# A change to a kernel

A Trainium2 kernel in raw Bass. Each change is traced through the code before it is run; then its result is given, and at the end why.

## The inputs

From the reference program:

~~~python
D_MODEL = 1024
BATCH = 1
SEQ = 512
DEPTH = 1
CHUNK = 64
QBLK = 128
A_QBLK = CHUNK
HEAD_DIM = 64
A_HEADS = 8
A_DIM = A_HEADS * HEAD_DIM
IDX_HEADS = 8
IDX_DIM = 64
TOPK_MAX = 256
B_HEADS = 8
B_DIM = B_HEADS * HEAD_DIM
C_HEADS = 4
C_HEAD_DIM = 128
C_DIM = C_HEADS * C_HEAD_DIM
N_MEM = 256
N_BRANCH = 3
D_FF = ((8 * D_MODEL // 3 + 255) // 256) * 256
REL_BUCKETS = 32
REL_MAX_DIST = 128
EPS = 1e-6
SPLIT_SIZES = (A_DIM, A_DIM, A_DIM, IDX_HEADS * IDX_DIM, IDX_DIM, IDX_HEADS,
               B_DIM, B_DIM, B_DIM, C_DIM, N_BRANCH * D_MODEL)
N_IN = sum(SPLIT_SIZES)
DEPTH_2 = 2
N_A = DEPTH_2 // 2
N_B = DEPTH_2 - N_A
PLE_DIM = 256
ROPE_THETA = 10000.0
A_HEADS_2 = 4
A_DQK = 128
A_DV = 256
A_QK = A_HEADS_2 * A_DQK
A_VW = A_HEADS_2 * A_DV
A_CONV = 4
A_CHUNK = 64
A_COLS = 2 * A_QK + 3 * A_VW + 2 * A_HEADS_2
B_KV_HEADS = 4
B_HD = 128
DILATED_GROUPS = ((128, 1), (512, 4), (2048, 16))
B_GROUPS = len(DILATED_GROUPS)
B_QW = B_GROUPS * B_KV_HEADS * B_HD
def setup_inputs(seed=0):
    out = dict(first_inputs(seed))
    for name, value in second_inputs(seed + 1).items():
        if name != "x":
            out[name + "_2"] = value
    return out
def setup_inputs(seed=0):
    import zlib
    import numpy as np
    out = dict(_drawn_inputs(seed))
    spreads = {}
    factors = {'b_gate': 8.0,
     'g_mem': 8.0,
     'g_mix_post': 3.319,
     'g_ffn_pre': 3.147,
     'g_ffn_post': 4.719,
     'hnorm_a_2': 3.598,
     'norm_kv_2': 8.0,
     'knorm_2': 8.0,
     'norm_b_2': 8.0,
     'qnorm_b_2': 8.0,
     'ple_norm_2': 7.307}
    for name, (base, spread) in spreads.items():
        noise = np.random.default_rng([zlib.crc32(name.encode()), seed]).standard_normal(out[name].shape)
        drawn = base * np.exp(spread * noise) if base else spread * noise
        out[name] = __import__('jax').numpy.asarray(drawn.astype(out[name].dtype))
    for name, factor in factors.items():
        out[name] = (out[name] * factor).astype(out[name].dtype)
    return out
~~~

## The kernel

This version passes the check below. Parts that the changes do not touch are left out, as marked.

~~~python
from contextlib import ExitStack
import math
import numpy as np
import concourse.bass as bass
from concourse import mybir
F32 = mybir.dt.float32
F32R = mybir.dt.float32r
ALU = mybir.AluOpType
ACT = mybir.ActivationFunctionType
AX_X = mybir.AxisListType.X
ds = bass.ds
P = 128
S = 512
NT = S // P
D = 1024
KD = D // P
SLAB = 2048
HALF = 512
# ... lines 19 to 22 left out
EPS = 1e-6
# ... lines 24 to 30 left out
STAGES = [("mk", 2), ("mv", 2), ("cq", 2), ("ik", 1), ("iq", 2), ("aqk", 4), ("av", 2), ("bqk", 4),
          ("bv", 2), ("gate", 24), ("wout", 4), ("ffn_in", NF), ("ffn_out", NF // 2),
# ... lines 33 to 39 stand in the diff
    g = a = v = 0
    for name, n in STAGES:
        BASE[name], EV_A[name], EV_V[name] = g, a, v
        da, dv = SHARES.get(name, (n, n))
# ... lines 44 to 48 left out
TR = {}
_n = 0
for _name, _k in TRANSPOSES:
    TR[_name] = _n
# ... lines 53 to 65 left out
V_GAIN = {n: 8 * i for i, n in enumerate(["x", "mem", "ffn", "a2", "kv3", "b3", "g0", "g1"])}
# ... lines 67 to 72 left out
def constants():
# ... lines 74 to 89 left out
    rope = np.stack([np.cos(ang), np.sin(ang)], 1).astype(np.float32)
# ... lines 91 to 96 left out
    pick = np.zeros((4, 4, P), np.float32)
    for h in range(4):
# ... lines 99 to 104 stand in the diff
BESIDE_A, RATE_A = [("bqk", s) for s in range(4)], 2
def slabs_begun(beside, rate, step):
# ... lines 107 to 113 left out
def over_slabs(eng, stage, body, first=0, count=None, unroll=2):
# ... lines 115 to 126 left out
def _program(nc, A, ctx):
    SB0 = 16512
    ARENA = 115
    def place(name, kib, words, dtype=F32, parts=P):
        return nc.alloc_sbuf_tensor_at(name, [parts, words], dtype, offset=SB0 + int(kib * 1024))
    def arena(name, kib, words, dtype=F32, parts=P):
        return place(name, ARENA + kib, words, dtype, parts)
    def sem(name):
        return ctx.enter_context(nc.semaphore(name))
# ... lines 136 to 140 left out
    h_hi = place("h_hi", 64, KD * S, F32R)
    h_lo = place("h_lo", 80, KD * S, F32R)
    sq = place("sq", 96, len(SQ) * P)
    dil = place("dil", 99.5, 1280)
    rope = place("rope", 104.5, NT * 128)
    pick = place("pick", 106.5, 4 * P)
    gain_row = place("gain_row", 108.5, D)
# ... lines 148 to 168 left out
    head_ss = small("head_ss", 16)
    head_ms = small("head_ms", 16)
    head_rs = small("head_rs", 16)
    top8 = small("top8", 24)
    def const(name):
        return sq[:, SQ[name] * P:(SQ[name] + 1) * P]
    ROW = NT * D
# ... lines 176 to 195 left out
    aqkT = arena("aqkT", 32, 8 * S)
    ya_hi, ya_lo = arena("ya_hi", 32, 4 * S, F32R), arena("ya_lo", 40, 4 * S, F32R)
    av = arena("av", 58, NT * HALF)
# ... lines 199 to 203 left out
    prob = [arena(f"prob{a}", 82 + 2 * a, S) for a in range(4)]
    probT = [place(f"probT{a}", 99.5 + 2 * a, S) for a in range(2)]
# ... lines 206 to 215 left out
    o2, z2 = arena("o2", 33, ROW), arena("z2", 49, ROW)
# ... lines 217 to 224 left out
    p_rows = place("p_rows", 64, NT * 256)
    pT_hi, pT_lo = place("pT_hi", 68, 2 * S, F32R), place("pT_lo", 72, 2 * S, F32R)
    k3, v3 = arena("k3", 16, NT * HALF), arena("v3", 24, NT * HALF)
    k3T, z3T = arena("k3T", 32, 4 * S), arena("z3T", 40, 4 * S)
# ... lines 229 to 240 stand in the diff
    ld_vec, ld_const = sem("ld_vec"), sem("ld_const")
    ld_x, ld_mem = [sem("ld_x0"), sem("ld_x1")], [sem("ld_mem0"), sem("ld_mem1")]
    ld_onehot, bias_out, ld_bias, ld_gain, ld_p = (sem(n) for n in ("ld_onehot", "bias_out", "ld_bias", "ld_gain", "ld_p"))
    ld_gates, ld_late = sem("ld_gates"), sem("ld_late")
    slab_in = [sem("slab_in0"), sem("slab_in1")]
    hi_made, lo_made, slab_used = sem("hi_made"), sem("lo_made"), sem("slab_used")
    ev_a, ev_v = sem("emptied_by_scalar"), sem("emptied_by_vector")
    raw_init = sem("raw_init")
    t_done, t_hi, t_lo = sem("transposed"), sem("transposed_hi"), sem("transposed_lo")
    n_sq, n_ms, n_rs, n_xs = sem("norm_sumsq"), sem("norm_meansq"), sem("norm_rstd"), sem("norm_scaled")
    r_tile, r_cols, tile_done = sem("resid_tile_updated"), sem("resid_cols_updated"), sem("whole_tile_done")
    chain_v, chain_a = sem("vector_chain"), sem("scalar_chain")
    col_made, bias_mm, bias_row_made = sem("col_made"), sem("bias_mm"), sem("bias_row_made")
    x_mm, x_relu, x_acc = sem("index_mm"), sem("index_relu"), sem("index_acc")
    at_log, at_neg, at_exp, at_norm = sem("logits"), sem("logits_negated"), sem("exponents"), sem("probs")
    at_tr, at_trc, at_out, at_hi, at_lo = (sem(n) for n in ("probs_T", "probs_T_copied", "attn_out", "attn_hi", "attn_lo"))
    selected = sem("selected")
    sums_made, st_sl = sem("sums_constants"), sem("stick_sp_lo")
    at_y = sem("attn_bank_read")
    mask_made, offset_made = sem("masks_made"), sem("offset_made")
    st_z, st_ln, st_sp, st_r, st_a, st_am, st_pv, st_hi, st_lo = (sem(n) for n in (
        "stick_z", "stick_ln", "stick_sp", "stick_r", "stick_a", "stick_masked", "stick_pv", "stick_hi", "stick_lo"))
    cv, cv_sig = sem("conv_done"), sem("conv_sig")
    merge_step, ffn_step = sem("merge_step"), sem("ffn_step")
    lo_merged, lo_ffn, cv_mul = sem("merged_lo_made"), sem("ffn_lo_made"), sem("conv_first_silu")
    iw_T, iw_made = sem("index_weights_T"), sem("index_weights")
    m_abs, m_rows, m_colT, m_cols = (sem(n) for n in ("gate_rows_ln", "gate_rows", "gate_cols_T", "gate_cols"))
# ... lines 268 to 274 stand in the diff
    def wait_tile(eng, stage, t, c=0):
        if t < NT - 1:
            eng.wait_ge(tile_done, (NT - 1) * (GROUP_NO[stage] + c) + t + 1)
        else:
            eng.wait_ge(slab_used, BASE[stage] + COUNT[stage] // GROUPS[stage] * (c + 1))
# ... lines 280 to 294 left out
        def load(stage, pieces, first=0, count=None, unroll=2):
# ... lines 296 to 302 left out
        def columns(w, c0, rows=D, width=256):
# ... lines 304 to 334 left out
        for rows, v in ((slice(V_CONV, V_CONV + 16), A["conv_a_2"][0:2]), (slice(V_CONV + 16, V_HEAD), A["conv_a_2"][2:4])):
# ... lines 336 to 388 left out
    def _(pool):
        pool.memset(half_neg[:], -0.5).then_inc(raw_init, 1)
        def split_lo(g0, g1):
            def one(g, slot):
                pool.wait_ge(hi_made, g + 1)
                pool.tensor_tensor(slot_of(w_lo, slot), slot_of(raw, slot), slot_of(w_hi, slot).bitcast(F32),
                                   ALU.subtract).then_inc(lo_made, 1)
            n = g1 - g0
            if n >= 4:
                with pool.Fori(0, n // 2) as i:
                    for s in range(2):
                        one(g0 + s + 2 * i, (g0 + s) % 2)
                if n % 2:
                    one(g1 - 1, (g1 - 1) % 2)
            else:
                for g in range(g0, g1):
                    one(g, g % 2)
# ... lines 406 to 431 left out
        split_lo(0, BASE["mk"] + 2)
        root("x")
        pool.wait_ge(n_xs, SCALED["x"] + NT)
        split_lo(BASE["mk"] + 2, BASE["bqk"] + 1)
# ... lines 436 to 442 stand in the diff
            pool.tensor_tensor(offset[u % 2][:, 0:n], bias[:, h * S:(h + 1) * S][:, 0:n][:, ::-1], masks[:, ROW_AT[t]:ROW_AT[t] + n],
                               ALU.add).then_inc(offset_made, 1)
# ... lines 445 to 471 left out
        root("kv3")
        def rope_root(n):
            pool.wait_ge(rp_ms, n + 1)
# ... lines 475 to 487 stand in the diff
    def _(pe):
        def mm(out, lhsT, rhs, start, stop, **kw):
            return pe.matmul(out, lhsT, rhs, start=start, stop=stop, **kw)
# ... lines 491 to 494 left out
        def transposes(name, rows, tiles, tok_tiles=NT, first=0):
            scaled = SCALED.get(name)
            for k in range(first, first + tiles):
                n = TR[name] + k
                if n >= 4:
                    pe.wait_ge(t_lo, n - 3)
                if name == "y2":
                    pe.wait_ge(m_y, k // 2 + 1)
                for t in range(tok_tiles):
                    if k == 0 and scaled is not None:
                        pe.wait_ge(n_xs, scaled + t + 1)
                    ins = pe.transpose(banks[:, 4 + n % 4, t * P:(t + 1) * P], rows(t)[:, k * P:(k + 1) * P], const("ident"))
                ins.then_inc(t_done, 1)
        def wait_slab(stage, i, s, j, unroll=2):
# ... lines 509 to 516 left out
        def transposed_ahead(name, rows, tok_tiles=NT, begun=False):
            def ready(k):
# ... lines 519 to 532 left out
        def gemm_T(stage, x_hi, x_lo, kt=KD, tok=S, first=0, count=None, after=None):
            def body(i, s, j, ready=None):
# ... lines 535 to 537 left out
                for b in range(2):
                    for k in range(kt):
                        if b == 0 and ready is not None:
                            ready(k)
                        ins = mm3(banks[:, 2 * slot + b, 0:tok], hi[:, k, b * P:(b + 1) * P], lo[:, k, b * P:(b + 1) * P],
# ... lines 543 to 555 stand in the diff
                        at_ = slice(k * S + t * P, k * S + (t + 1) * P)
                        ins = mm3(banks[:, 4 * half + t, :], x_hi[:, at_], x_lo[:, at_], hi[:, k % 4, :], lo[:, k % 4, :], k == 0, k == kt - 1)
                    if s == per - 1 and t < NT - 1:
                        ins.then_inc(tile_done, 1)
                ins.then_inc(slab_used, 1)
        def wait_emptied(a, v):
            pe.wait_ge(ev_a, a)
            pe.wait_ge(ev_v, v)
        def gemm_rows(stage, x_hi, x_lo, kt=KD, tok=S, width=256, first=0, count=None, after=None, between=None):
# ... lines 565 to 595 left out
        def attn_logits(u, make):
            if u >= 2:
                pe.wait_ge(at_neg, u - 1)
            make(u).then_inc(at_log, 1)
        def attn_transposes(u, src, ntiles):
            pe.wait_ge(at_norm, u + 1)
            if u >= 1:
                pe.wait_ge(at_trc, u)
            for kt in range(ntiles):
                ins = pe.transpose(banks[:, 6, kt * P:(kt + 1) * P], src[:, kt * P:(kt + 1) * P], const("ident"))
            ins.then_inc(at_tr, 1)
# ... lines 607 to 620 left out
        U_C, U_A, U_D = 0, 16, 48
        for step in range(16 + LAG_OUT):
# ... lines 623 to 649 left out
        for t in range(1, NT):
            for h in range(8):
# ... lines 652 to 655 left out
                rows = slice(64 * (h % 2), 64 * (h % 2) + 64)
                mm(banks[:, 4 + n % 4, 0:(t + 1) * P], iqT[rows, (h // 2) * S + t * P:(h // 2) * S + (t + 1) * P],
                   ikT[rows, 0:(t + 1) * P], True, True).then_inc(x_mm, 1)
                n += 1
        gemm_T("aqk", h_hi, h_lo, first=1, count=3)
        gemm_rows("av", h_hi, h_lo)
# ... lines 662 to 689 stand in the diff
            slot = wait_slab("gate", i, s, s + 6 * i, 6)
            hi, lo = (slot_of(w, slot, 12 * P).rearrange("p (k c) -> p k c", k=12) for w in (w_hi, w_lo))
# ... lines 692 to 696 left out
            ins.then_inc(slab_used, 1)
        def stick_tiles(h):
            return [flat[:, stick_at(h) + TILE_AT[kt]:stick_at(h) + TILE_AT[kt] + TILE_N[kt]] for kt in range(NT)]
        def stick_z_mm(h):
            rows = slice(64 * (h % 2), 64 * (h % 2) + 64)
# ... lines 702 to 721 left out
        for step in range(1, 8 + 2):
# ... lines 723 to 753 left out
        def gemm_whole(stage, x_hi, x_lo, ready=None):
            n = COUNT[stage]
            for s in range(n):
                slot = wait_slab(stage, 0, s, s)
                hi, lo = (slot_of(w, slot).rearrange("p (q d) -> p q d", q=2) for w in (w_hi, w_lo))
                for q, t in [(q, t) for q in range(2) for t in range(NT)] if s < n - 1 else [(q, t) for t in range(NT) for q in range(2)]:
                    k = 2 * s + q
                    if ready is not None and t == 0:
                        ready(k)
                    at_ = slice(k * S + t * P, k * S + (t + 1) * P)
                    for half in range(2):
                        c = slice(half * 512, half * 512 + 512)
                        ins = mm3(banks[:, 2 * t + half, :], x_hi[:, at_], x_lo[:, at_], hi[:, q, c], lo[:, q, c],
                                  k == 0, k == 2 * n - 1)
                    if k == 2 * n - 1 and t < NT - 1:
                        ins.then_inc(tile_done, 1)
                ins.then_inc(slab_used, 1)
        gemm_whole("wout", merged_hi, merged_lo, lambda k: pe.wait_ge(lo_merged, k + 1))
        def body_ffn(i, s, j, ready=None):
# ... lines 773 to 783 left out
        def body_gt(i, s, j, ready=None):
# ... lines 785 to 812 left out
        for step in range(4 + 1):
# ... lines 814 to 835 left out
        pe.wait_ge(m_h, 16)
        pe.wait_ge(ld_p, 16)
# ... lines 838 to 887 stand in the diff
            for w in range(3):
                k0 = max(0, n - 256) if w == 0 else 0
                ins = mm(banks[:, 3 * (u % 2) + w, 0:n - k0], q3T[:, (4 * w + h) * S + t * P:(4 * w + h) * S + (t + 1) * P],
                         k3T[:, h * S + k0:h * S + n], True, True)
            return ins
        for step in range(16 + LAG_OUT):
# ... lines 894 to 898 left out
            if step >= LAG_OUT:
                u = U_D + step - LAG_OUT
                h, t = divmod(step - LAG_OUT, 4)
                pe.wait_ge(at_trc, u + 1)
                if t == 0:
                    pe.wait_ge(at_y, h)
                for kt in range(t + 1):
                    ins = mm(banks[:, 7, t * P:(t + 1) * P], v3[:, kt * HALF + h * P:kt * HALF + (h + 1) * P],
                             prob3T[u % 2][:, kt * P:(kt + 1) * P], kt == 0, kt == t)
                ins.then_inc(at_out, 1)
# ... lines 909 to 915 stand in the diff
        act.dma_start(onehot[:], A["c_onehot"]).then_inc(ld_onehot, 16)
        links = [0]
        def link(ins):
            links[0] += 1
            ins.then_inc(chain_a, 1)
            act.wait_ge(chain_a, links[0])
        def split_hi(i, stage, s, unroll=2):
            if BASE[stage] + s + 1 >= SLABS:
                return
            g, slot, turn = at(BASE[stage], i, s + 1, unroll)
            act.wait_ge(slab_in[slot], 32 * (turn + 1))
            if BASE[stage] + s + 1 >= 2:
                act.wait_ge(slab_used, g - 1)
            act.activation(slot_of(w_hi, slot), slot_of(raw, slot), ACT.Copy).then_inc(hi_made, 1)
        def each_slab(stage, empty, first=0, count=None, unroll=2, split_first=True):
# ... lines 931 to 942 left out
        def to_T(dst, tok=S, scale=1.0, shift=0):
# ... lines 944 to 946 left out
        def to_rows(dst, width, tiles=NT):
# ... lines 948 to 956 left out
        def sigmoid_rows(dst):
            rows = dst[:].rearrange("p (t d) -> p t d", d=D)
# ... lines 959 to 972 left out
        def split_group(stage, c, split_first=True):
            per = COUNT[stage] // WIDE[stage]
            for s in range(per * c, per * (c + 1)):
                if s or split_first:
                    split_hi(0, stage, s)
        def sigmoid_group(stage, c, half, dst):
            for t in range(NT):
# ... lines 980 to 987 stand in the diff
                act.wait_ge(t_done, n + 1)
                scale = 1.0 if gain is None else col[:, gain + k:gain + k + 1]
                act.activation(dst[:, k * tok:(k + 1) * tok], banks[:, 4 + n % 4, 0:tok], ACT.Copy, scale=scale).then_inc(t_hi, 1)
        def exponents(u, buf, n):
            act.wait_ge(at_neg, u + 1)
            act.activation(buf[:, 0:n], buf[:, 0:n], ACT.Exp, bias=negmax[:, word_of(u):word_of(u) + 1], scale=-1.0,
                           accum_out=total[:, word_of(u):word_of(u) + 1]).then_inc(at_exp, 1)
        def copy_probs(u, dst, n, tr=None):
            act.wait_ge(at_tr, u + 1)
            if u >= 2:
                act.wait_ge(at_out, u - 1)
            act.activation(dst[:, 0:n], banks[:, 6, 0:n], ACT.Copy).then_inc(at_trc, 1)
        U_C, U_A, U_D = 0, 16, 48
# ... lines 1001 to 1033 left out
        for step in range(16 + LAG_OUT):
# ... lines 1035 to 1046 left out
        for t in range(1, NT):
            for h in range(8):
# ... lines 1049 to 1051 left out
                act.activation(relu[:, (n % 2) * S:(n % 2) * S + (t + 1) * P], banks[:, 4 + n % 4, 0:(t + 1) * P], ACT.Relu,
                               scale=0.125).then_inc(x_relu, 1)
# ... lines 1054 to 1057 left out
        each_slab("aqk", to_T(aqkT, scale=0.125), 1, 1)
        each_slab("aqk", to_T(aqkT), 2, 2)
        each_slab("av", to_rows(av, HALF))
# ... lines 1061 to 1070 stand in the diff
                act.activation(ya_hi[:, pair * S:(pair + 1) * S], banks[:, 7, :], ACT.Copy).then_inc(at_hi, 1)
            beside(BESIDE_A, RATE_A, step, empty_a)
        each_slab("bv", to_rows(bv, HALF), 0, 1)
        split_hi(0, "bv", 1)
        act.preload_act_table_set("natural_log_exp_and_others")
        for step in range(8 + 2):
# ... lines 1077 to 1094 left out
            if step >= 2 and step % 2 == 1:
                pair = (step - 2) // 2
# ... lines 1097 to 1127 left out
                    act.wait_ge(r_tile, NT * (stage == "ffn_out") + step)
# ... lines 1129 to 1161 left out
        for c in range(2):
            split_group("v2", c)
            for t in (0, 2):
                wait_tile(act, "v2", t, c)
                act.activation(rows_v[:, t, 2 * c:2 * c + 2, 0:256], banks[:, 4 * (1 - c) + t, :].rearrange("p (h c) -> p h c", h=2),
                               ACT.Copy).then_inc(ev_a, 1)
        for c in range(2):
            split_group("o2", c)
            sigmoid_group("o2", c, 1 - c, o2)
# ... lines 1171 to 1176 stand in the diff
        for step in range(4 + 2):
            if step < 4:
# ... lines 1179 to 1199 left out
        def gated_addition(out_stage, g_name, gate_stage, plain_stage, cols_before, next_norm):
            for c in range(2):
                split_group(out_stage, c, out_stage == "wout3")
                for t in range(NT):
                    act.wait_ge(ev_v, EV_V[out_stage] + 4 * c + t + 1)
                    square_columns(g_name, c, t)
            split_hi(0, plain_stage, 0)
            for t in range(NT):
                wait_tile(act, plain_stage, t)
                ins = act.activation(ple_proj[:, t * D:t * D + 512], banks[:, 2 * t, :], ACT.Copy)
            ins.then_inc(ev_a, 1)
            split_hi(0, gate_stage, 0)
            transposed_hi(g_name, KD, V_GAIN[g_name], h_hi)
            for c in range(2):
                split_group(gate_stage, c, False)
                sigmoid_group(gate_stage, c, c, ple_gate)
                if next_norm is not None:
                    for t in range(NT):
                        act.wait_ge(r_cols, cols_before + 4 * c + t + 1)
                        square_columns(next_norm, c, t)
# ... lines 1220 to 1259 stand in the diff
                n = (step % 4 + 1) * P
                buf = prob3[u % 4]
                b = word_of(u)
                act.wait_ge(at_neg, u + 1)
# ... lines 1264 to 1266 left out
                act.activation(rest, rest, ACT.Exp, bias=negmax[:, b + 2:b + 3], scale=-1.0, accum_out=total[:, b + 1:b + 2]).then_inc(at_exp, 1)
# ... lines 1268 to 1272 left out
    def _(dve):
        links = [0]
        def link(ins):
            links[0] += 1
            ins.then_inc(chain_v, 1)
            dve.wait_ge(chain_v, links[0])
        def each_slab(stage, empty, first=0, count=None):
# ... lines 1280 to 1284 left out
        def to_T(dst, tok=S, scale=1.0):
# ... lines 1286 to 1288 left out
        def to_rows(dst, width, tiles=NT):
            rows = dst[:].rearrange("p (t d) -> p t d", d=width)
# ... lines 1291 to 1307 left out
                dve.wait_ge(n_sq, SQUARES[norm] + (8 if norm in ("g0", "kv3", "g1") else tiles))
# ... lines 1309 to 1314 left out
        def scaled_rows(norm, root_no, src, dst, tiles=NT):
# ... lines 1316 to 1318 left out
        def transposed_lo(name, tiles, gain, hi, lo, tok=S, first=0):
            for k in range(first, tiles):
                n = TR[name] + k
                dve.wait_ge(t_hi, n + 1)
                scale = 1.0 if gain is None else col[:, gain + k:gain + k + 1]
                dve.scalar_tensor_tensor(out=lo[:, k * tok:(k + 1) * tok], in0=banks[:, 4 + n % 4, 0:tok], scalar=scale,
                                         in1=hi[:, k * tok:(k + 1) * tok].bitcast(F32), op0=ALU.mult, op1=ALU.subtract).then_inc(t_lo, 1)
        def normalise(u, buf, n):
            dve.wait_ge(at_exp, u + 1)
            b = word_of(u)
            link(dve.reciprocal(inverse[:, b:b + 1], total[:, b:b + 1]))
            dve.tensor_scalar(buf[:, 0:n], buf[:, 0:n], inverse[:, b:b + 1], None, ALU.mult).then_inc(at_norm, 1)
# ... lines 1331 to 1333 left out
        U_C, U_A, U_D = 0, 16, 48
# ... lines 1335 to 1357 left out
        for step in range(16 + LAG_OUT):
# ... lines 1359 to 1372 left out
        to_T(aqkT, scale=0.125)(0, 0, 0, BASE["aqk"] % 2)
# ... lines 1374 to 1399 left out
        def select(n):
            rnd, phase, t = n // 6, n // 3 % 2, 1 + n % 3
            c = slice(ROW_AT[t], ROW_AT[t] + (t + 1) * P)
            src, eight = (work if rnd else masks)[:, c], top8[:, 8 * (t - 1):8 * t]
# ... lines 1404 to 1411 left out
        for stage, s, empty in [("aqk", s, to_T(aqkT, scale=0.125 if s < 2 else 1.0)) for s in range(1, 4)] + \
# ... lines 1413 to 1416 left out
            dve.wait_ge(slab_used, BASE[stage] + s + 1)
            empty(0, s, s, (BASE[stage] + s) % 2)
        dve.wait_ge(selected, n_select)
        for t in range(1, NT):
            n = (t + 1) * P
            ins = dve.tensor_scalar(masks[:, ROW_AT[t]:ROW_AT[t] + n], work[:, ROW_AT[t]:ROW_AT[t] + n], TAKEN, NEG, ALU.not_equal, ALU.mult)
        ins.then_inc(mask_made, 1)
# ... lines 1424 to 1430 stand in the diff
                dve.wait_ge(offset_made, step + 1)
                dve.tensor_tensor_reduce(out=prob[u % 4][:, 0:n], in0=banks[:, 4 + u % 2, 0:n], in1=offset[step % 2][:, 0:n], scale=-1.0,
# ... lines 1433 to 1439 stand in the diff
            beside(BESIDE_A, RATE_A, step, empty_a)
        each_slab("bv", to_rows(bv, HALF), 0, 1)
        dve.tensor_copy(sums_r[:], sq[:, SQ["ntri"] * P:(SQ["ntri"] + 2) * P]).then_inc(sums_made, 1)
        for step in range(8 + 2):
# ... lines 1444 to 1461 left out
            if step >= 2 and step % 2 == 1:
                pair = (step - 2) // 2
# ... lines 1464 to 1578 left out
        for step in range(4 + 2):
# ... lines 1580 to 1610 left out
        def gated_addition(out_stage, g_name, gate_stage, plain_stage):
# ... lines 1612 to 1621 left out
            ins.then_inc(ev_v, 1)
            transposed_lo(g_name, KD, V_GAIN[g_name], h_hi, h_lo)
            dve.wait_ge(ev_v, EV_V[plain_stage] + 1)
            gates, proj = (b[:].rearrange("p (t d) -> p t d", t=NT) for b in (ple_gate, ple_proj))
            for j in range(2 * NT):
                t, c = j % NT, slice(512 * (j // NT), 512 * (j // NT) + 512)
                dve.wait_ge(ev_a, EV_A[gate_stage] + j + 1)
                link(dve.tensor_tensor(gates[:, t, c], gates[:, t, c], proj[:, t, c], ALU.mult))
                dve.tensor_tensor(R3[:, t, c], R3[:, t, c], gates[:, t, c], ALU.add).then_inc(r_cols, 1)
        gated_addition("wout2", "g0", "pg0", "pp0")
# ... lines 1632 to 1693 stand in the diff
                u, t = U_D + step, step % 4
                n = (t + 1) * P
                n0 = min(n, 256)
                b = word_of(u)
                dve.wait_ge(at_log, u + 1)
# ... lines 1699 to 1758 left out
~~~

## The check

Each version is built for the chip and then run in the instruction-level simulator with its race detector on. The run must end, and the outputs must be finite and agree with the reference within bounds. A version can fail by a data race, a semaphore race, a deadlock, NaN or inf, wrong values, a read of memory that it has not written, or a refusal by the build. The simulator fills memory that was never written with NaN and refuses most reads of bytes that still belong to an earlier tile.

## Change 1, to the kernel above

~~~diff
--- before.py
+++ after.py
@@ -33,7 +33,7 @@
           ("gt2", 1), ("qk2", 4), ("v2", 4), ("o2", 4), ("z2", 4), ("wout2", 4), ("pp0", 1), ("pg0", 4),
           ("kv3", 4), ("q3", 6), ("z3", 2), ("wout3", 2), ("pp1", 1), ("pg1", 4)]
 WHOLE = ("wout", "ffn_out", "pp0", "pp1")
-SHARES = {"wout": (0, 1), "ffn_out": (0, 1), "pp0": (1, 1), "pp1": (1, 1), "gt2": (0, 1), "o2": (8, 0), "z2": (8, 8), "q3": (12, 0), "pg0": (8, 0),
+SHARES = {"wout": (0, 1), "ffn_out": (0, 1), "pp0": (1, 1), "pp1": (1, 1), "gt2": (0, 1), "o2": (8, 0), "z2": (8, 8), "kv3": (2, 6), "q3": (0, 12), "pg0": (8, 0),
           "pg1": (8, 0), "wout2": (0, 8), "wout3": (0, 8)}
 BASE, EV_A, EV_V, COUNT = {}, {}, {}, dict(STAGES)
 def _number_stages():
@@ -99,6 +99,8 @@
         pick[h, h] = 1.0
     return {"c_sq": sq.reshape(P, -1), "c_onehot": onehot, "c_rope": rope, "c_dil": dil,
             "c_pick": pick.reshape(4, -1)}
+def head_and_tile(n):
+    return 2 * (n // 8) + n % 2, n % 8 // 2
 N_VEC = 12
 LAG_T, LAG_OUT = 3, 4
 BESIDE_C, RATE_C = [("ik", 0), ("iq", 0), ("iq", 1)], 3
@@ -229,12 +231,14 @@
     q3 = [arena(f"q3{g}", 48 + 8 * g, NT * HALF) for g in range(3)]
     q3T = arena("q3T", 0, 12 * S)
     rope_gc, rope_gs = arena("rope_gc", 72, NT * P), arena("rope_gs", 74, NT * P)
-    rope_t = arena("rope_t", 76, HALF)
-    rope_u = arena("rope_u", 82, HALF)
+    rope_u = [arena("rope_u0", 76, HALF), arena("rope_u1", 82, HALF)]
+    rope_sq = arena("rope_sq", 84, NT * HALF)
+    p_rows2 = arena("p_rows2", 78, NT * 256)
+    pT2_hi, pT2_lo = arena("pT2_hi", 48, 2 * S, F32R), arena("pT2_lo", 52, 2 * S, F32R)
     prob3 = [arena(f"prob3{a}", 64 + 6 * a, 3 * S) for a in range(4)]
     prob3T = [place(f"prob3T{a}", 80 + 2 * a, S) for a in range(2)]
     prob_y = place("prob_y", 84, S)
-    y3_hi, y3_lo = arena("y3_hi", 48, 4 * S, F32R), arena("y3_lo", 56, 4 * S, F32R)
+    y3_hi, y3_lo = place("y3_hi", 64, 4 * S, F32R), place("y3_lo", 72, 4 * S, F32R)
     banks = ctx.enter_context(nc.psum_tensor("banks", [P, 8, 512], F32))
     flat = banks[:].rearrange("p b n -> p (b n)")
     scratch = nc.dram_tensor("bias_scratch", (8, SPAN), F32, kind="Internal")
@@ -268,7 +272,8 @@
     m_s, m_e, m_em, m_w, m_out, m_h, m_ss, m_ms, m_rs, m_y = (sem(n) for n in (
         "mlstm_s", "mlstm_decay", "mlstm_masked", "mlstm_w", "mlstm_out", "mlstm_h", "mlstm_ss", "mlstm_ms", "mlstm_rs", "mlstm_y"))
     v1_ones = sem("v1_ones")
-    rp_ms, rp_rs, rp_done, rp_T, rp_Tc = (sem(n) for n in ("rope_ms", "rope_rs", "rope_done", "rope_T", "rope_T_copied"))
+    rp_sq, rp_ms, rp_rs, rp_done, rp_T, rp_Tc = (sem(n) for n in (
+        "rope_squares", "rope_ms", "rope_rs", "rope_done", "rope_T", "rope_T_copied"))
     out_done = sem("out_done")
     def slot_of(tensor, slot, words=SLAB):
         return tensor[:, slot * SLAB:slot * SLAB + words]
@@ -436,7 +441,7 @@
         pool.wait_ge(mask_made, 1)
         pool.wait_ge(ld_bias, 16)
         for u in range(32):
-            h, t = divmod(u, 4)
+            h, t = head_and_tile(u)
             n = (t + 1) * P
             if u >= 2:
                 pool.wait_ge(at_neg, 16 + u - 1)
@@ -475,13 +480,13 @@
             pool.tensor_tensor(head_rs[:, 0:16], head_ms[:, 0:16], half_neg[:, 0:16], ALU.pow).then_inc(rp_rs, 1)
         split_lo(BASE["kv3"] + 1, BASE["kv3"] + 4)
         rope_root(0)
-        split_lo(BASE["q3"], BASE["q3"] + 3)
+        split_lo(BASE["q3"], BASE["q3"] + 4)
         rope_root(1)
-        split_lo(BASE["q3"] + 3, BASE["q3"] + 5)
+        split_lo(BASE["q3"] + 4, BASE["q3"] + 6)
         rope_root(2)
-        split_lo(BASE["q3"] + 5, BASE["z3"] + 1)
+        split_lo(BASE["z3"], BASE["z3"] + 2)
         rope_root(3)
-        split_lo(BASE["z3"] + 1, BASE["pp1"] + 1)
+        split_lo(BASE["z3"] + 2, BASE["pp1"] + 1)
         root("g1")
         split_lo(BASE["pp1"] + 1, SLABS)
     @block.tensor
@@ -543,13 +548,17 @@
                                   x_hi[:, k * tok:(k + 1) * tok], x_lo[:, k * tok:(k + 1) * tok], k == 0, k == kt - 1)
                 ins.then_inc(slab_used, 1)
             slabs_after(after, stage, body, first, count)
-        def gemm_wide(stage, c, x_hi, x_lo, half, kt=KD, ready=None):
+        def gemm_wide(stage, c, x_hi, x_lo, half, kt=KD, ready=None, bank_free=None, between=None):
             per = kt // 4
             for s in range(per):
                 g = BASE[stage] + per * c + s
                 pe.wait_ge(lo_made, g + 1)
                 hi, lo = (slot_of(w, g % 2).rearrange("p (k c) -> p k c", k=4) for w in (w_hi, w_lo))
+                if s and between is not None:
+                    between()
                 for t in range(NT):
+                    if s == 0 and bank_free is not None:
+                        bank_free(t)
                     for k in range(4 * s, 4 * s + 4):
                         if t == 0 and ready is not None:
                             ready(k)
@@ -662,28 +671,34 @@
         pe.wait_ge(ev_a, EV_A["bqk"])
         pe.wait_ge(ev_v, EV_V["bqk"])
         pe.wait_ge(x_relu, 24)
-        def a_logits(u):
-            h, t = divmod(u - U_A, 4)
-            rows = slice(64 * (h % 2), 64 * (h % 2) + 64)
-            n = (t + 1) * P
-            return mm(banks[:, 4 + u % 2, 0:n], aqkT[rows, (h // 2) * S + t * P:(h // 2) * S + (t + 1) * P],
-                      aqkT[rows, (4 + h // 2) * S:(4 + h // 2) * S + n], True, True)
+        def pair_logits(n):
+            pe.wait_ge(at_neg, U_A + n)
+            for m in (n, n + 1):
+                h, t = head_and_tile(m)
+                rows = slice(64 * (m % 2), 64 * (m % 2) + 64)
+                w = (t + 1) * P
+                mm(banks[:, 4 + m % 2, 0:w], aqkT[rows, (h // 2) * S + t * P:(h // 2) * S + (t + 1) * P],
+                   aqkT[rows, (4 + h // 2) * S:(4 + h // 2) * S + w], True, True).then_inc(at_log, 1)
+        def pair_outputs(n):
+            pe.wait_ge(at_trc, U_A + n + 2)
+            pair, t = n // 8, n % 8 // 2
+            if t == 0:
+                pe.wait_ge(at_lo, 4 + pair)
+            for kt in range(t + 1):
+                for b in range(2):
+                    h = 2 * pair + b
+                    ins = mm(banks[64 * b:64 * b + 64, 7, t * P:(t + 1) * P], av[:, kt * HALF + h * 64:kt * HALF + (h + 1) * 64],
+                             probT[b][:, kt * P:(kt + 1) * P], kt == 0, kt == t, skip_group_check=True)
+                    if kt == t:
+                        ins.then_inc(at_out, 1)
         for step in range(32 + LAG_OUT):
-            if step < 32:
-                attn_logits(U_A + step, a_logits)
+            if step < 32 and step % 2 == 0:
+                pair_logits(step)
             if 0 <= step - LAG_T < 32:
                 u = U_A + step - LAG_T
-                attn_transposes(u, prob[u % 4], (u - U_A) % 4 + 1)
-            if step >= LAG_OUT:
-                u = U_A + step - LAG_OUT
-                h, t = divmod(step - LAG_OUT, 4)
-                pe.wait_ge(at_trc, u + 1)
-                if t == 0 and h % 2 == 0:
-                    pe.wait_ge(at_lo, 4 + h // 2)
-                for kt in range(t + 1):
-                    ins = mm(banks[64 * (h % 2):64 * (h % 2) + 64, 7, t * P:(t + 1) * P],
-                             av[:, kt * HALF + h * 64:kt * HALF + (h + 1) * 64], probT[u % 2][:, kt * P:(kt + 1) * P], kt == 0, kt == t)
-                ins.then_inc(at_out, 1)
+                attn_transposes(u, prob[u % 4], head_and_tile(u - U_A)[1] + 1)
+            if step > LAG_OUT and step % 2 == 1:
+                pair_outputs(step - LAG_OUT - 1)
             if step < 32:
                 products_beside(BESIDE_A, RATE_A, step)
         def gate_slab(i, s):
@@ -838,50 +853,53 @@
         transposes("p0", lambda t: p_rows[:, t * 256:(t + 1) * 256], 2)
         gemm_wide("wout2", 0, y2_hi, y2_lo, 0, ready=transposed_ahead("y2", rows_of(o2)))
         gemm_wide("wout2", 1, y2_hi, y2_lo, 1)
-        def gated_addition(g_name, gate_stage, plain_stage):
-            gemm_whole(plain_stage, pT_hi, pT_lo)
+        def gated_addition(g_name, gate_stage, plain_stage, p_hi, p_lo):
+            gemm_whole(plain_stage, p_hi, p_lo)
             pe.wait_ge(ev_a, EV_A[gate_stage])
             pe.wait_ge(ev_v, EV_V[gate_stage])
             gemm_wide(gate_stage, 0, h_hi, h_lo, 0, ready=transposed_ahead(g_name, rows_of(xs)))
             gemm_wide(gate_stage, 1, h_hi, h_lo, 1)
-        gated_addition("g0", "pg0", "pp0")
+        gated_addition("g0", "pg0", "pp0", pT_hi, pT_lo)
         gemm_wide("kv3", 0, h_hi, h_lo, 0, ready=transposed_ahead("kv3", rows_of(xs)))
         gemm_wide("kv3", 1, h_hi, h_lo, 1)
         def rope_transposes(group):
+            half = (group + 1) % 2
             pe.wait_ge(rp_done, group + 1)
             src = k3 if group == 0 else q3[group - 1]
             for h in range(4):
-                n = 4 * group + h
-                if n >= 4:
-                    pe.wait_ge(rp_Tc, n - 3)
                 for t in range(NT):
-                    ins = pe.transpose(banks[:, n % 4, t * P:(t + 1) * P], src[:, t * HALF + h * P:t * HALF + (h + 1) * P], const("ident"))
+                    ins = pe.transpose(banks[:, 4 * half + h, t * P:(t + 1) * P], src[:, t * HALF + h * P:t * HALF + (h + 1) * P], const("ident"))
                 ins.then_inc(rp_T, 1)
+        def rope_copied(group):
+            return lambda b: pe.wait_ge(rp_Tc, 4 * group + b + 1)
+        def rows_of_p1():
+            pe.wait_ge(ev_v, EV_V["q3"] + 8)
+            pe.wait_ge(ld_p, 32)
+            transposes("p1", lambda t: p_rows2[:, t * 256:(t + 1) * 256], 2)
         wait_emptied(EV_A["q3"], EV_V["q3"])
         gemm_wide("q3", 0, h_hi, h_lo, 0, ready=transposed_ahead("b3", rows_of(xs)))
-        gemm_wide("q3", 1, h_hi, h_lo, 1)
-        pe.wait_ge(ev_a, EV_A["q3"] + 4)
         rope_transposes(0)
-        pe.wait_ge(ev_a, EV_A["q3"] + 8)
-        gemm_wide("q3", 2, h_hi, h_lo, 1)
+        gemm_wide("q3", 1, h_hi, h_lo, 1, bank_free=rope_copied(0))
+        pe.wait_ge(ev_v, EV_V["q3"] + 4)
         rope_transposes(1)
-        pe.wait_ge(ev_a, EV_A["z3"])
+        gemm_wide("q3", 2, h_hi, h_lo, 0, bank_free=rope_copied(1), between=rows_of_p1)
+        pe.wait_ge(t_lo, TR["g1"])
+        rope_transposes(2)
+        free = rope_copied(2)
         for s in range(COUNT["z3"]):
             g = BASE["z3"] + s
             pe.wait_ge(lo_made, g + 1)
             hi, lo = (slot_of(w, g % 2).rearrange("p (k c) -> p k c", k=KD) for w in (w_hi, w_lo))
             for b in range(2):
+                free(2 * s + b)
                 for k in range(KD):
                     ins = mm3(banks[:, 4 + 2 * s + b, :], hi[:, k, b * P:(b + 1) * P], lo[:, k, b * P:(b + 1) * P],
                               h_hi[:, k * S:(k + 1) * S], h_lo[:, k * S:(k + 1) * S], k == 0, k == KD - 1)
             ins.then_inc(slab_used, 1)
-        rope_transposes(2)
+        pe.wait_ge(ev_v, EV_V["q3"] + 12)
         rope_transposes(3)
         wait_emptied(EV_A["wout3"], EV_V["wout3"])
         pe.wait_ge(rp_Tc, 16)
-        pe.wait_ge(ld_p, 32)
-        transposes("p1", lambda t: p_rows[:, t * 256:(t + 1) * 256], 2)
-        pe.wait_ge(t_lo, TR["g1"])
         def d_logits(u):
             h, t = divmod(u - U_D, 4)
             n = (t + 1) * P
@@ -909,7 +927,7 @@
         pe.wait_ge(at_lo, 12)
         for c in range(2):
             gemm_wide("wout3", c, y3_hi, y3_lo, c, kt=4)
-        gated_addition("g1", "pg1", "pp1")
+        gated_addition("g1", "pg1", "pp1", pT2_hi, pT2_lo)
     @block.scalar
     def _(act):
         act.dma_start(rel_sb[:], A["rel_bias"]).then_inc(ld_onehot, 16)
@@ -980,8 +998,7 @@
                 wait_tile(act, stage, t, c)
                 act.activation(dst[:, t * D + 512 * c:t * D + 512 * c + 512], banks[:, 4 * half + t, :], ACT.Sigmoid).then_inc(ev_a, 1)
         def load_p(layer):
-            act.wait_ge(slab_used, BASE[("wout2", "wout3")[layer]])
-            act.dma_start(p_rows[:].rearrange("p (t d) -> p t d", t=NT), A["p_2"][layer].rearrange("(t p) d -> p t d", p=P)).then_inc(ld_p, 16)
+            act.dma_start((p_rows, p_rows2)[layer][:].rearrange("p (t d) -> p t d", t=NT), A["p_2"][layer].rearrange("(t p) d -> p t d", p=P)).then_inc(ld_p, 16)
         def transposed_hi(name, tiles, gain, dst, tok=S, first=0):
             for k in range(first, tiles):
                 n = TR[name] + k
@@ -1061,10 +1078,10 @@
         empty_a = {("bqk", s): to_T(bqkT, scale=0.125 if s < 2 else 1.0) for s in range(4)}
         for step in range(32 + LAG_OUT):
             if step < 32:
-                exponents(U_A + step, prob[(U_A + step) % 4], (step % 4 + 1) * P)
+                exponents(U_A + step, prob[(U_A + step) % 4], (head_and_tile(step)[1] + 1) * P)
             if 0 <= step - LAG_T < 32:
                 u = U_A + step - LAG_T
-                copy_probs(u, probT[u % 2], ((step - LAG_T) % 4 + 1) * P)
+                copy_probs(u, probT[u % 2], (head_and_tile(step - LAG_T)[1] + 1) * P)
             if (step - LAG_OUT) % 8 == 7 and step >= LAG_OUT:
                 pair = (step - LAG_OUT) // 8
                 act.wait_ge(at_out, U_A + 8 * pair + 8)
@@ -1171,6 +1188,7 @@
         for c in range(2):
             split_group("z2", c)
             sigmoid_group("z2", c, 1 - c, z2)
+        act.wait_ge(slab_used, BASE["wout2"])
         load_p(0)
         act.wait_ge(m_cols, 1)
         act.activation(em_col[:], em_col[:], ACT.Exp).then_inc(m_cols, 1)
@@ -1220,40 +1238,62 @@
         gated_addition("wout2", "g0", "pg0", "pp0", 0, "kv3")
         split_hi(0, "kv3", 0)
         transposed_hi("kv3", KD, V_GAIN["kv3"], h_hi)
-        kv_rows = [k3[:].rearrange("p (t d) -> p t d", t=NT), v3[:].rearrange("p (t d) -> p t d", t=NT)]
-        for c in range(2):
-            split_group("kv3", c, False)
-            for t in (0, 2):
-                wait_tile(act, "kv3", t, c)
-                act.activation(kv_rows[c][:, t, :], banks[:, 4 * c + t, :], ACT.Copy).then_inc(ev_a, 1)
-        split_hi(0, "q3", 0)
-        transposed_hi("b3", KD, V_GAIN["b3"], h_hi)
-        def window_rows(c):
+        def rope_squares(group):
+            stage, c = ("kv3", 0) if group == 0 else ("q3", group - 1)
+            half = 0 if group == 0 else (group + 1) % 2
             for t in range(NT):
-                wait_tile(act, "q3", t, c)
-                act.activation(q3[c][:, t * HALF:(t + 1) * HALF], banks[:, 4 * (c > 0) + t, :], ACT.Copy).then_inc(ev_a, 1)
+                wait_tile(act, stage, t, c)
+                act.activation(rope_sq[:, t * HALF:(t + 1) * HALF], banks[:, 4 * half + t, :], ACT.Square).then_inc(rp_sq, 1)
+        def rope_scale(group):
+            src, emptied = (k3, EV_V["kv3"]) if group == 0 else (q3[group - 1], EV_V["q3"] + 4 * (group - 1))
+            act.wait_ge(rp_rs, group + 1)
+            for t in range(NT):
+                act.wait_ge(ev_v, emptied + t + 1)
+                for h in range(4):
+                    x = src[:, t * HALF + h * P:t * HALF + (h + 1) * P]
+                    ins = act.activation(x, x, ACT.Copy, scale=head_rs[:, 4 * t + h:4 * t + h + 1])
+            ins.then_inc(rp_done, 1)
         def rope_copies(group):
+            half = (group + 1) % 2
             for h in range(4):
                 n = 4 * group + h
                 dst = k3T[:, h * S:(h + 1) * S] if group == 0 else q3T[:, (n - 4) * S:(n - 3) * S]
                 act.wait_ge(rp_T, n + 1)
-                act.activation(dst, banks[:, n % 4, :], ACT.Copy).then_inc(rp_Tc, 1)
-        split_group("q3", 0, False)
-        window_rows(0)
-        split_group("q3", 1)
-        window_rows(1)
-        rope_copies(0)
-        split_group("q3", 2)
-        window_rows(2)
-        rope_copies(1)
-        for s in range(COUNT["z3"]):
-            split_hi(0, "z3", s)
+                act.activation(dst, banks[:, 4 * half + h, :], ACT.Copy).then_inc(rp_Tc, 1)
+        def empty_z3(s):
             act.wait_ge(slab_used, BASE["z3"] + s + 1)
             act.activation(z3T[:, 2 * s * S:2 * (s + 1) * S], flat[:, 2048 + 1024 * s:3072 + 1024 * s], ACT.Sigmoid).then_inc(ev_a, 1)
+        split_hi(0, "kv3", 1)
+        rope_squares(0)
+        split_hi(0, "kv3", 2)
+        rope_scale(0)
+        split_hi(0, "kv3", 3)
+        for t in (0, 2):
+            wait_tile(act, "kv3", t, 1)
+            act.activation(v3[:, t * HALF:(t + 1) * HALF], banks[:, 4 + t, :], ACT.Copy).then_inc(ev_a, 1)
+        split_hi(0, "q3", 0)
+        transposed_hi("b3", KD, V_GAIN["b3"], h_hi)
+        load_p(1)
+        split_hi(0, "q3", 1)
+        rope_squares(1)
+        split_hi(0, "q3", 2)
+        rope_copies(0)
+        rope_scale(1)
+        split_hi(0, "q3", 3)
+        rope_squares(2)
+        split_hi(0, "q3", 4)
+        rope_copies(1)
+        rope_scale(2)
+        split_hi(0, "q3", 5)
+        transposed_hi("p1", 2, None, pT2_hi)
+        rope_squares(3)
+        split_hi(0, "z3", 0)
         rope_copies(2)
+        rope_scale(3)
+        empty_z3(0)
+        split_hi(0, "z3", 1)
+        empty_z3(1)
         rope_copies(3)
-        load_p(1)
-        transposed_hi("p1", 2, None, pT_hi)
         for step in range(16 + LAG_OUT):
             if step < 16:
                 u = U_D + step
@@ -1424,7 +1464,7 @@
         empty_a = {("bqk", s): to_T(bqkT, scale=0.125 if s < 2 else 1.0) for s in range(4)}
         for step in range(32 + LAG_OUT):
             if step < 32:
-                u, t = U_A + step, step % 4
+                u, t = U_A + step, head_and_tile(step)[1]
                 n = (t + 1) * P
                 dve.wait_ge(at_log, u + 1)
                 dve.wait_ge(at_tr, u - 3)
@@ -1433,7 +1473,7 @@
                                          scalar=3.0e38, op0=ALU.add, op1=ALU.min,
                                          accum_out=negmax[:, word_of(u):word_of(u) + 1]).then_inc(at_neg, 1)
             if 1 <= step <= 32:
-                normalise(U_A + step - 1, prob[(U_A + step - 1) % 4], ((step - 1) % 4 + 1) * P)
+                normalise(U_A + step - 1, prob[(U_A + step - 1) % 4], (head_and_tile(step - 1)[1] + 1) * P)
             if (step - LAG_OUT) % 8 == 7 and step >= LAG_OUT:
                 pair = (step - LAG_OUT) // 8
                 output_lo(5 + pair, banks[:, 7, :], ya_hi, ya_lo, pair)
@@ -1632,62 +1672,54 @@
         dve.wait_ge(r_cols, 8)
         scaled_rows("kv3", mean_squares("kv3"), resid, xs)
         transposed_lo("kv3", KD, V_GAIN["kv3"], h_hi, h_lo)
-        kv_rows = [k3[:].rearrange("p (t d) -> p t d", t=NT), v3[:].rearrange("p (t d) -> p t d", t=NT)]
-        def empty_kv(c):
-            for t in (1, 3):
-                wait_tile(dve, "kv3", t, c)
-                dve.tensor_copy(kv_rows[c][:, t, :], banks[:, 4 * c + t, :]).then_inc(ev_v, 1)
-        def norm_and_rope(src, gain, n):
-            heads, w = 4, HALF
-            for t in range(NT) if n < 2 else ():
-                for half in range(2):
-                    lo_, hi_ = slice(half * 64, half * 64 + 64), slice((1 - half) * 64, (1 - half) * 64 + 64)
-                    cos, sin = rope[:, t * P:t * P + 64], rope[:, t * P + 64:t * P + 128]
-                    g0, g1 = gain_row[:, gain + lo_.start:gain + lo_.stop], gain_row[:, gain + hi_.start:gain + hi_.stop]
-                    dve.tensor_tensor(rope_gc[:, t * P + lo_.start:t * P + lo_.stop], cos, g0, ALU.mult)
-                    ins = dve.scalar_tensor_tensor(out=rope_gs[:, t * P + lo_.start:t * P + lo_.stop], in0=sin, scalar=1.0 if half else -1.0,
-                                                   in1=g1, op0=ALU.mult, op1=ALU.mult)
-            if n < 2:
-                link(ins)
+        def rope_tables(gain):
+            cos_sin = rope[:].rearrange("p (t s c) -> p t s c", t=NT, s=2)
+            gains = gain_row[:, gain:gain + P].rearrange("p (s c) -> p s c", s=2)
+            gc, gs = (b[:].rearrange("p (t s c) -> p t s c", t=NT, s=2) for b in (rope_gc, rope_gs))
+            for half in range(2):
+                cos, sin = cos_sin[:, :, 0, :], cos_sin[:, :, 1, :]
+                own, other = (gains[:, s, :].unsqueeze(1).broadcast_to([P, NT, 64]) for s in (half, 1 - half))
+                dve.tensor_tensor(gc[:, :, half, :], cos, own, ALU.mult)
+                ins = dve.scalar_tensor_tensor(out=gs[:, :, half, :], in0=sin, scalar=1.0 if half else -1.0, in1=other,
+                                               op0=ALU.mult, op1=ALU.mult)
+            link(ins)
+        def rope_rows(group):
+            stage, c, dst = ("kv3", 0, k3) if group == 0 else ("q3", group - 1, q3[group - 1])
+            half = 0 if group == 0 else (group + 1) % 2
             for t in range(NT):
-                x = src[:, t * w:(t + 1) * w]
-                link(dve.tensor_tensor(rope_t[:, 0:w], x, x, ALU.mult))
-                ins = dve.tensor_reduce(head_ss[:, heads * t:heads * (t + 1)], rope_t[:, 0:w].rearrange("p (h c) -> p h c", h=heads), AX_X, ALU.add)
-                link(ins)
-            dve.tensor_scalar(head_ms[:, 0:NT * heads], head_ss[:, 0:NT * heads], 1.0 / P, EPS, ALU.mult, ALU.add).then_inc(rp_ms, 1)
-            dve.wait_ge(rp_rs, n + 1)
-            for t in range(NT):
-                x = src[:, t * w:(t + 1) * w].rearrange("p (h c) -> p h c", h=heads)
-                a = rope_t[:, 0:w].rearrange("p (h c) -> p h c", h=heads)
-                b = rope_u[:, 0:w].rearrange("p (h c) -> p h c", h=heads)
-                rs = head_rs[:, heads * t:heads * (t + 1)].unsqueeze(2).broadcast_to([P, heads, P])
-                gc = rope_gc[:, t * P:(t + 1) * P].unsqueeze(1).broadcast_to([P, heads, P])
-                gs = [rope_gs[:, t * P + 64 * k:t * P + 64 * k + 64].unsqueeze(1).broadcast_to([P, heads, 64]) for k in range(2)]
-                link(dve.tensor_tensor(x, x, rs, ALU.mult))
-                dve.tensor_tensor(a, x, gc, ALU.mult)
-                dve.tensor_tensor(b[:, :, 0:64], x[:, :, 64:128], gs[0], ALU.mult)
-                link(dve.tensor_tensor(b[:, :, 64:128], x[:, :, 0:64], gs[1], ALU.mult))
-                ins = dve.tensor_tensor(x, a, b, ALU.add)
-                if t < NT - 1:
-                    link(ins)
-            ins.then_inc(rp_done, 1)
-            dve.wait_ge(rp_done, n + 1)
+                bank, turned = banks[:, 4 * half + t, :], rope_u[t % 2]
+                x = bank.rearrange("p (h c) -> p h c", h=4)
+                u = turned[:].rearrange("p (h c) -> p h c", h=4)
+                gc = rope_gc[:, t * P:(t + 1) * P].unsqueeze(1).broadcast_to([P, 4, P])
+                gs = [rope_gs[:, t * P + 64 * k:t * P + 64 * k + 64].unsqueeze(1).broadcast_to([P, 4, 64]) for k in range(2)]
+                wait_tile(dve, stage, t, c)
+                dve.tensor_tensor(u[:, :, 0:64], x[:, :, 64:128], gs[0], ALU.mult)
+                link(dve.tensor_tensor(u[:, :, 64:128], x[:, :, 0:64], gs[1], ALU.mult))
+                dve.wait_ge(rp_sq, 4 * group + t + 1)
+                link(dve.tensor_tensor(x, x, gc, ALU.mult))
+                dve.tensor_tensor(dst[:, t * HALF:(t + 1) * HALF], bank, turned[:], ALU.add).then_inc(ev_v, 1)
+                ins = dve.tensor_reduce(head_ss[:, 4 * t:4 * t + 4], rope_sq[:, t * HALF:(t + 1) * HALF].rearrange("p (h c) -> p h c", h=4),
+                                        AX_X, ALU.add)
+            link(ins)
+            dve.tensor_scalar(head_ms[:, 0:16], head_ss[:, 0:16], 1.0 / P, EPS, ALU.mult, ALU.add).then_inc(rp_ms, 1)
         dve.wait_ge(ld_gain, 64)
         dve.wait_ge(ld_late, 48)
-        empty_kv(0)
-        dve.wait_ge(ev_v, EV_V["kv3"] + 2)
-        dve.wait_ge(ev_a, EV_A["kv3"] + 2)
-        norm_and_rope(k3, 0, 0)
-        empty_kv(1)
+        rope_tables(0)
+        rope_rows(0)
+        dve.wait_ge(ev_v, EV_V["kv3"] + 4)
+        rope_tables(P)
+        for t in (1, 3):
+            wait_tile(dve, "kv3", t, 1)
+            dve.tensor_copy(v3[:, t * HALF:(t + 1) * HALF], banks[:, 4 + t, :]).then_inc(ev_v, 1)
         transposed_lo("b3", KD, V_GAIN["b3"], h_hi, h_lo)
-        for group in range(3):
-            dve.wait_ge(ev_a, EV_A["q3"] + 4 * group + 4)
-            norm_and_rope(q3[group], P, group + 1)
+        rope_rows(1)
+        rope_rows(2)
+        transposed_lo("p1", 2, None, pT2_hi, pT2_lo)
+        rope_rows(3)
         for s in range(COUNT["z3"]):
             dve.wait_ge(ev_a, EV_A["z3"] + s + 1)
             part = z3T[:, 2 * s * S:2 * (s + 1) * S]
             dve.tensor_tensor(part, flat[:, 2048 + 1024 * s:3072 + 1024 * s], part, ALU.mult).then_inc(ev_v, 1)
-        transposed_lo("p1", 2, None, pT_hi, pT_lo)
         dve.wait_ge(rp_Tc, 16)
         for step in range(16 + LAG_OUT):
             if step < 16:
~~~

### Trace

1. Hunks in order.
 - SHARES: kv3 becomes (2,6), q3 becomes (0,12).
 - `head_and_tile` is new.
 - Buffers: `rope_t` goes. `rope_u` becomes a pair at arena 76 and 82, `rope_sq` at 84 (8 KiB), `p_rows2` at 78 (4 KiB), `pT2_hi/lo` at 48 and 52 (4 KiB each). `y3_hi/lo` move to place 64 and 72.
 - Semaphore `rp_sq` is added.
 - Pool: the head order in the offset loop, and the split_lo cut points.
 - PE: `gemm_wide` gains hooks; A attention is issued in pairs; rope transposes use a whole half of the banks; p1 transposes move into q3 group 2.
 - Scalar: load_p, squares, scaling, copies. Vector: head order, then rope straight from PSUM.

2. Pair order. `head_and_tile(n)`: n=0 gives (0,0), n=1 (1,0), n=2 (0,1), n=7 (1,3), n=8 (2,0), n=31 (7,3). All 32 pairs are covered, and Pool, PE, Scalar and Vector use the same function. Parity n%2 equals h%2, so `rows` by m%2 agrees with h%2.

3. Do the paired logits overrun a bank? `pe.wait_ge(at_neg, U_A + n)` precedes writes to banks 4 and 5 for units n, n+1; all earlier units up to n-1 are then read. At n=0 it needs 16, supplied by the C phase. The two matmuls sit in different row tiles (rows 0–63 and 64–127) and write different banks, 4 and 5, so the row-tile collision in the Trainium skill's PSUM page does not arise.

4. Can the pairs deadlock? At even step s PE waits for at_neg of s-1. Vector makes that after at_log s-1 (issued two steps earlier), offset_made s, and at_tr U_A+s-4 (`at_tr, u-3` with u=U_A+s-1). PE at step s-1 issued transposes of unit s-4, making at_tr U_A+s-3. This is enough. For s=2: unit 1 needs at_tr 14, all from C.
 The transposes at step s cover unit s-3 and need at_norm s-2, which Vector makes in its step s-2. This closes.

5. `pair_outputs(n)` runs at odd step n+5: steps 5, 7, ..., 35, so n=0..30. It waits for at_trc of unit n+1, transposed at step n+4. At step n+5 unit n+2 is transposed first; `attn_transposes` waits at_norm of n+2 and at_trc of n+1. Scalar's copy of unit n+2 needs `at_out, u-1` = U_A+n+1, so it waits for the first output of the pair, which PE issues next in queue. PE itself does not wait on that copy before the outputs. Next step n+6: the transpose of n+3 waits at_trc of n+2, already able to proceed. No cycle.
 Does probT[0] get overwritten early? Unit n+2's copy to probT[0] waits U_A+n+1, which is the b=0 last matmul; b=1 reads probT[1]. In the loop, kt==t for b=0 comes after all earlier b=0 reads. It closes. The old C-phase units end at at_out 16.

6. Outputs in bank 7: b=0 at partitions 0–63, b=1 at 64–127, interleaved by kt. The starts fall in different quadrants, so by the PSUM page one group's first_mm clears only its own quadrants; `t` columns of one quadrant are serial. `at_lo, 4+pair` at t==0 guards reuse. Scalar reads the pair after at_out U_A+8·pair+8, at step with (step-4)%8==7, i.e. step 11 for pair 0. PE issues n=6 at step 11: eight outputs. Between them PE's step-11 outputs need at_trc up to unit 7, transposed at step 10. At step 13 PE waits at_lo 4+1, made by Vector's step 11. The order at Scalar within step 11 copies unit 8 first, which needs at_out U_A+7: the first output of n=6, fine.

7. kv3 on PE. Group 0 goes to banks 0–3, group 1 to banks 4–7. Vector: `rope_rows(0)` increments ev_v four times, then two v3 copies: 6. Scalar's v3: 2. Shares match. q3 is 12 on Vector. `wait_emptied(EV_A["q3"], EV_V["q3"])` holds q3 until kv3 is emptied.
 wait_tile uses tile_done for t<3 and slab_used for t=3; counts per group unchanged.

8. Two readers of one bank: Scalar squares bank t and Vector reads the same bank for `u`, both only behind wait_tile. Vector: `dve.tensor_tensor(u[:, :, 0:64], x[:, :, 64:128], gs[0], ALU.mult)` waits for nothing from Scalar; `rp_sq` is waited only before the in-place write. Is this a PSUM bank conflict? 
 The Trainium skill's PSUM page says that ScalarE-read with VectorE-read on one bank and quadrant collides on silicon. Whether the simulator counts two reads as a conflict is not settled by any printed line. For a data race in the ordinary sense a write is needed: the only write, `link(dve.tensor_tensor(x, x, gc, ALU.mult))`, stands behind `dve.wait_ge(rp_sq, 4 * group + t + 1)`. For group 3, t=3 that is 16 of 16 increments. This read pair stays open as a risk.

9. Are the rope operands legal and defined? The `u` products take one PSUM input and one SBUF table; the sum takes PSUM `bank` and SBUF `turned`, so no instruction has two PSUM tensors. The in-place PSUM write is fp32. `link` covers both `u` halves and the in-place product before the sum. `rope_tables(P)` rewrites tables only after the group-0 products in the same queue, past several links.
 Values: rotation is linear, so scaling afterwards by `head_rs` gives the same result; squares come from raw x before the in-place write.

10. Reuse of statistics. `rope_squares(1)` follows `rope_scale(0)` on Scalar, which waited rp_rs 1, hence rp_ms 1, hence the reduces of `rope_sq`. Pool's `rope_root(1)` overwrites `head_rs` after rp_ms 2, which needs squares(1), queued behind scale(0). The same holds for groups 2 and 3.

11. q3 bank traffic. Transposes 0 go to banks 4–7 after all b3 columns were consumed; q3 c=1 waits rp_Tc 1..4 per bank. Transposes 1 go to banks 0–3 after ev_v +4; c=2 waits rp_Tc 5..8. p1 uses banks 6 and 7 after ev_v +8; `t_lo, TR["g1"]` then frees them for transposes 2. z3 bank 4+2s+b waits rp_Tc 9..12. Transposes 3 use banks 0–3 after ev_v +12. `rp_Tc, 16` precedes the D logits.

12. Cycle through the slabs? `split_hi(0,"q3",s)` prepares slab s+1.
 - Pool finishes q3 slabs 0–3 before root 1: slab 3 is split by `split_hi(0, "q3", 2)`, before scale(1).
 - Slab 5 is split by `("q3", 4)` before scale(2), where root 2 is needed.
 - z3 slab 0 comes from `("q3", 5)`, needing q3 slab 4 used, which PE signals before calling `between()`.
 - z3 slab 1 is split before scale(3), needing all q3 used; PE's second half of c=2 needs only p1's loads and earlier events.
 - p1: Scalar waits t_done, Vector's p1 lo follows rope_rows(2), needing squares(2), already issued.
 Every wait is met by earlier work.

13. Memory. `rope_sq` ends at 16512+(115+92)·1024 = 228480 bytes, below 229376. `pT2` (48–56) covers q3[0], whose last reader, transposes 1, precedes p1 in PE's queue; prob3 starts at 64. `p_rows2` (78–82) meets prob3[2] (76–82), first written after rp_Tc 16, after the p1 transposes. `rope_sq` and `rope_u` meet prob3[2..3] likewise later.
 `load_p(1)` follows the waits of `transposed_hi("b3")`; earlier tenants of 78–82 stand in lines left out, as do the places of `xs`, `ple_gate` and `ple_proj` beside pT2.
 `y3` at place 64–80 is exactly h_hi: its last reader z3 precedes the D outputs, and g1's rewrite waits on wout3's emptying.

14. Removed waits: the old `slab_used` wait of load_p(0) is now explicit before the call; layer 1 no longer writes over h_hi, so its wait is not needed. `rp_done` waits on Vector go with rope moving its last step to Scalar; PE still waits rp_done, and the Scalar copies count 16.

15. Weighing: no deadlock, count mismatch or unwritten read was found. The riskiest new access is Vector's in-place PSUM product beside Scalar's Square, closed by the `rp_sq` wait. The residual risks are the unordered reads of one bank in step 8 (a bank conflict if reads count) and the unseen tenants of step 13. The forecast is a pass.

Verdict before the run: it passes the check (chance of passing: 66 in 100).

### Result

The version failed with a data race.

~~~text
PsumBankConflict: PSUM bank conflict (core 0): Activation READ(banks) and the earlier DVE READ(banks) both use PSUM bank 0, partitions 0-31, and nothing orders them: the earlier instruction is DVE instruction #855 and engine Activation is only synchronized with DVE instructions through #849.
Prior Instruction I-10847 : DVE TensorTensor out=[dt.float32@rope_u0_169_set+64:[[512, 128], [128, 4], [1, 64]]] in=[dt.float32@banks_set:[[4096, 128], [128, 4], [1, 64]], dt.float32@rope_gs_168_set+64:[[512, 128], [0, 4], [1, 64]]] op=AluOpType.mult  update:S[vector_chain]++1
Current Instruction I-8860 : ACT Activation wait:S[whole_tile_done]>=40 out=[dt.float32@rope_sq_171_set:[[2048, 128], [1, 512]]] in=[dt.float32@banks_set:[[4096, 128], [1, 512]], 0, 1, 0] func=ActivationFunctionType.Square  update:S[rope_squares]++1
~~~

## Trying a fix

Step 8 found this fault. Scalar's Square waits `whole_tile_done` 40 (kv3, tile 0); Vector's #855 is the second `rope_u0` product, in bank 0. Each waits only for the tensor engine. Moving the existing `rp_sq` wait above both products orders all four tiles in all four groups.

~~~diff
--- before.py
+++ after.py
@@ -1694,7 +1694,7 @@
                 gs = [rope_gs[:, t * P + 64 * k:t * P + 64 * k + 64].unsqueeze(1).broadcast_to([P, 4, 64]) for k in range(2)]
                 wait_tile(dve, stage, t, c)
+                dve.wait_ge(rp_sq, 4 * group + t + 1)
                 dve.tensor_tensor(u[:, :, 0:64], x[:, :, 64:128], gs[0], ALU.mult)
                 link(dve.tensor_tensor(u[:, :, 64:128], x[:, :, 0:64], gs[1], ALU.mult))
-                dve.wait_ge(rp_sq, 4 * group + t + 1)
                 link(dve.tensor_tensor(x, x, gc, ALU.mult))
                 dve.tensor_tensor(dst[:, t * HALF:(t + 1) * HALF], bank, turned[:], ALU.add).then_inc(ev_v, 1)
~~~

All of Vector's accesses to a rope bank now follow Scalar's Square of it. No count changes, and Scalar's squares need nothing from the two `u` products of their tile, so the earlier wait adds no cycle. The v3 copies use different banks, and z3's second reader waits `ev_a`. What remains is a fault hidden behind the first, above all the unprinted tenants beside `pT2` and `p_rows2`. A pass is more likely than not. Chance of passing: 77 in 100.

The patched version passed the check.

The run confirms that moving the `rp_sq` wait closes the fault; the patched version was not run on a chip. This cures it and gives up only the overlap of the two `u` products with Square on their own tile. `wait_tile` in `rope_rows` is now implied by `rp_sq`. Scalar could instead wait for a count raised after the second product. The unprinted tenants stay unread; the run met no fault there.

## Why change 1 failed

The deciding rule is in the Trainium skill's PSUM page: two engines on one bank and quadrant at once collide, reads against reads included. If the two reads overlap, a chip raises `PSUM_COLLISION` and mostly returns wrong data (not run). Before the change Scalar alone emptied the q3 banks, the two engines took different kv3 tiles and so different banks, and `norm_and_rope` worked in SBUF behind `ev_a`.

The trace in hindsight. Step 8 went wrong. It found the exact pair and quoted the skill's rule, but it left the pair open as a risk on the ground that "For a data race in the ordinary sense a write is needed". The result reports a PSUM bank conflict between two reads as a data race, so no write was needed.

Step 15 is right that the `rp_sq` wait closes the in-place product, but it repeats the error by ranking that product as the riskiest access, calling the open reads a residual risk and forecasting a pass.

Step 10's claim holds: `rope_squares(1)` does follow `rope_scale(0)`.

To carry over. When a change lets two engines access one PSUM bank and quadrant, look for semaphore waits that order the two accesses, directly or through another engine, even where both are reads; a shared wait on the producing matmul orders neither reader against the other.
